# Transformer trunk with attention, gated delta-rule layers and feed-forward blocks

A Trainium2 kernel in Tile, and a series of changes to it. Each change is traced through the code, then its result is given.

The activations for 256 tokens stay in SBUF, and weights stream in by DMA and are split into high and low float32r parts. `dense` and `dense_tok` multiply these chunk by chunk on the tensor engine into PSUM accumulators from `dps` or `mps`. After each chunk, except the last one of a `dense` given `each`, `tick` advances every background generator by one `yield`, so small work such as `keys`, `invert`, `levels` and `group` is traced between the large matmuls. Tile derives the semaphores from tile accesses and gives out slots by tag; `issue_after` and manual dependencies add scheduling edges. The feed-forward `down` saves products by combining blocks in pairs, with mixed activations kept in pieces of `self.hs`.

## The inputs

The reference program's inputs, by name, type and shape:

~~~text
x: float32 [1, 256, 2048]
mixer_norm: float32 [2, 2048]
ffn_norm: float32 [2, 2048]
diff_w_qkv: float32 [1, 2048, 6144]
diff_q_norm: float32 [1, 128]
diff_k_norm: float32 [1, 128]
diff_lambda_q1: float32 [1, 128]
diff_lambda_k1: float32 [1, 128]
diff_lambda_q2: float32 [1, 128]
diff_lambda_k2: float32 [1, 128]
diff_subln: float32 [1, 256]
diff_w_o: float32 [1, 2048, 2048]
gdn_w_in: float32 [1, 2048, 12352]
gdn_conv_w: float32 [1, 4, 8192]
gdn_A_log: float32 [1, 32]
gdn_dt_bias: float32 [1, 32]
gdn_norm: float32 [1, 128]
gdn_w_out: float32 [1, 4096, 2048]
ffn_w_up: float32 [2, 2048, 11008]
ffn_conv_w: float32 [2, 3, 11008]
ffn_conv_b: float32 [2, 11008]
ffn_w_down: float32 [2, 5504, 2048]
~~~

## The kernel

This version passes the check below. Parts that the changes do not touch are left out, as marked.

~~~python
import math
from collections import deque
from contextlib import ExitStack
import concourse.bass as bass
import concourse.tile as tile
from concourse import mybir
F32 = mybir.dt.float32
I32 = mybir.dt.int32
F32R = mybir.dt.float32r
AF = mybir.ActivationFunctionType
ALU = mybir.AluOpType
AX = mybir.AxisListType
PSUM = bass.MemoryType.PSUM
DATA = mybir.DependencyInfo(mybir.DependencyClass.Sync, mybir.DependencyReason.DATA)
P = 128
T = 256
D = 2048
KD = D // P
EPS = 1e-6
ROOT = float(0x5f3759df)
CK = 4
WARM = 7
NPAIR = 6
GAP = 4, 3
HEAD = 7, 4
TAIL = 4, 8
LNEXP = "natural_log_exp_and_others"
class Trunk:
    def __init__(self, ctx, tc):
        self.tc, self.nc = tc, tc.nc
        nc = self.nc
        self.bg = deque()
        self.cp = ctx.enter_context(tc.tile_pool(name="cp", bufs=1))
        self.wp = ctx.enter_context(tc.tile_pool(name="wp", bufs=2))
        self.sp = ctx.enter_context(tc.tile_pool(name="sp", bufs=2))
        self.dps = ctx.enter_context(tc.tile_pool(name="dps", bufs=2, space=PSUM))
        self.dr = ctx.enter_context(tc.tile_pool(name="dr", bufs=1, space=bass.MemoryType.DRAM))
        self.mps = ctx.enter_context(tc.tile_pool(name="mps", bufs=4, space=PSUM))
        self.ones = self.cp.tile([P, P], F32, tag="ones", name="ones")
        nc.vector.memset(self.ones, 1.0)
        self.eps = self.cp.tile([P, 1], F32, tag="eps", name="eps")
        nc.vector.memset(self.eps, EPS)
        self.gx = self.cp.tile([P, KD + KD * T], F32, tag="x", name="x")
        self.x = self.gx[:, KD:].rearrange("p (k t) -> p k t", t=T)
        self.hs = self.cp.tile([P, KD * 2 * T], F32R, tag="h", name="h")
        self.h = self.rows(self.hs, KD)
        self.onesr = self.cp.tile([P, P], F32R, tag="onesr", name="onesr")
        nc.vector.tensor_copy(self.onesr, self.ones)
        self.squares = []
        self.ss = None
        self.stat = False
        nc.scalar.preload_act_table_set(LNEXP)
    def rows(self, t, n):
        return [t[:, k * 2 * T:(k + 1) * 2 * T].rearrange("p (i t) -> p i t", i=2) for k in range(n)]
    def mp(self):
        return self.mps.tile([P, 512], F32, tag="mp", name="mp")
    def spawn(self, gen):
        self.bg.append(gen)
    def tick(self):
        for g in list(self.bg):
            if next(g, self) is self:
                self.bg.remove(g)
    def slots(self):
        return [self.wp.tile([P, CK * T], dt, tag=tag, name=tag, bufs=4)
                for tag, dt in (("raw", F32), ("whi", F32R), ("wlo", F32R))]
# ... lines 66 to 75 left out
    def chunks(self, kt, ck):
        return [(k, min(ck, kt - k)) for k in range(0, kt, ck)]
    def firsts(self):
        return [(k, 1) for k in range(4)] + self.chunks(KD, 2)[2:]
    def dense_two(self, w, acts, done):
        nc = self.nc
        ps = [self.banks(), self.banks()]
# ... lines 83 to 85 left out
        for (k0, nk), bs in parts:
# ... lines 87 to 91 left out
            if nk == 1 and k0 % 2 == 0:
                slots = self.slots()
            hi, lo = self.weights(ap, 1 if k0 else 2, slots if nk == 1 else None, k0 % 2 * 2 * T if nk == 1 else 0)
            for i, b in enumerate(bs):
                for c in range(2):
                    s = slice(i * T + c * P, i * T + (c + 1) * P)
                    for k in range(nk):
                        a = acts(k0 + k)
                        first, last = k0 + k == 0, k0 + k == KD - 1
                        nc.tensor.matmul(ps[b][:, c, :], hi[:, k, s], self.turns(a), start=first, stop=False)
                        nc.tensor.matmul(ps[b][:, c, :T], lo[:, k, s], self.turns(a[:, :1, :]), start=False, stop=last)
                if k0 == cut:
                    done[b](ps[b])
            self.tick()
    def banks(self):
        return self.dps.tile([P, 2, 2 * T], F32, tag="ps", name="ps")
    def dense(self, w, kt, acts, tiles=2, wide=True, each=None, apart=False):
        nc = self.nc
        ps = None if each or apart else self.banks()
        bank = [ps[:, c] if ps else self.mp() for c in range(tiles)]
        n = 2 * T if wide else T
        for k0, nk in self.chunks(kt, CK):
            hi, lo = self.weights(w[:, k0:k0 + nk, :])
            steps = [(k, c) for k in range(nk) for c in range(tiles)]
            if k0 + nk == kt:
                if each:
                    self.finish(bank, hi, lo, k0, nk, acts, each)
                    continue
                steps = [(k, c) for c in range(tiles) for k in range(nk)]
            for k, c in steps:
                a = acts(k0 + k)
                first, last = k0 + k == 0, k0 + k == kt - 1
                s = slice(c * P, (c + 1) * P)
                nc.tensor.matmul(bank[c][:, :n], hi[:, k, s], self.turns(a[:, :n // T, :]), start=first, stop=False)
                self.passed = nc.tensor.matmul(
                    bank[c][:, :T], lo[:, k, s], self.turns(a[:, :1, :]), start=False, stop=last and wide)
                if not wide:
                    self.passed = nc.tensor.matmul(
                        bank[c][:, :T], hi[:, k, s], self.turns(a[:, 1:, :]), start=False, stop=last)
            self.tick()
        return bank if apart else ps
    def finish(self, bank, hi, lo, k0, nk, acts, each):
        nc = self.nc
        for c in range(2):
            s = slice(c * P, (c + 1) * P)
            for k in range(nk):
                a = self.turns(acts(k0 + k))
                nc.tensor.matmul(bank[c], hi[:, k, s], a, start=False, stop=False)
                nc.tensor.matmul(bank[c][:, :T], lo[:, k, s], self.turns(acts(k0 + k)[:, :1, :]), start=False, stop=k == nk - 1)
            each(c, bank[c].unsqueeze(1))
    def turns(self, a):
        return a.rearrange("p i (q j) -> p i j q", q=2)
    def halves(self, ps):
        return [ps[:, :, i * T:(i + 1) * T].rearrange("p c (j q) -> p c q j", q=2) for i in range(2)]
    def merge(self, ps, u, pool=None, scaled=True):
        nc = self.nc
        n = u.shape[1]
        if isinstance(ps, list) and pool is None:
            for c in range(n):
                self.merge(ps[c].unsqueeze(1), u[:, c:c + 1])
            return
        if isinstance(ps, list):
            t = pool.tile([P, 2, T], F32, tag="mt", name="mt", bufs=2)
# ... lines 155 to 169 left out
        t = pool.tile([P, 2, T], F32, tag="mt", name="mt", bufs=2)[:, :n]
        nc.scalar.copy(t.rearrange(v, q=2), small)
        nc.vector.tensor_tensor(u.rearrange(v, q=2), main, t.rearrange(v, q=2), ALU.add)
        if scaled:
            self.scale(u)
    def scale(self, u):
        self.nc.vector.tensor_tensor(u, u, self.rstd.unsqueeze(1).to_broadcast([P, u.shape[1], T]), ALU.mult)
    def dense_tok(self, w, kt, acts):
        nc = self.nc
        ps = self.banks()
        for k0, nk in self.chunks(kt, CK // 2):
            hi, lo = self.weights(w[:, k0:k0 + nk, :])
            for k in range(nk):
                a = acts(k0 + k)
                first, last = k0 + k == 0, k0 + k == kt - 1
                for c in range(2):
                    ah, al = (a[:, i, c * P:(c + 1) * P] for i in range(2))
                    wh, wl = self.turns(hi[:, k:k + 1, :]), self.turns(lo[:, k:k + 1, :])
                    nc.tensor.matmul(ps[:, c, :], ah, wh, start=first, stop=False)
                    nc.tensor.matmul(ps[:, c, :], ah, wl, start=False, stop=False)
                    self.passed = nc.tensor.matmul(ps[:, c, :], al, wh, start=False, stop=last)
            self.tick()
        return ps
    def h_acts(self, k):
        return self.h[k]
# ... lines 195 to 201 left out
    def add_squares(self):
        nc = self.nc
        for k in self.squares:
            if self.ss is None:
                self.ss = self.sp.tile([P, T], F32, tag="ss", name="ss", bufs=1)
                nc.scalar.square(self.ss, self.x[:, k, :])
                continue
            sq = self.sp.tile([P, T], F32, tag="sq", name="sq", bufs=2)
# ... lines 210 to 212 left out
    def first_squares(self, pool):
        nc = self.nc
        s2 = pool.tile([P, 2, T], F32, tag="s2", name="s2")
        for k in range(0, KD, 2):
            q2 = s2 if k == 0 else pool.tile([P, 2, T], F32, tag="sq", name="q2", bufs=2)
# ... lines 218 to 223 left out
        self.ss = self.sp.tile([P, T], F32, tag="ss", name="ss", bufs=1)
        nc.vector.tensor_tensor(self.ss, s2[:, 0, :], s2[:, 1, :], ALU.add)
        self.squares = []
    def norm_stat(self, wait=1, pool=None):
        nc = self.nc
        r = self.sp.tile([P, T + 2], F32, tag="rstd", name="rstd", bufs=1)
# ... lines 230 to 243 left out
        m = self.sp.tile([P, T + 2], F32, tag="sq", name="ms", bufs=2)
        nc.vector.tensor_scalar(m, ps[:, :T + 2], 1.0 / D, EPS, ALU.mult, ALU.add)
        with self.lnexp(last):
            self.root = nc.scalar.activation(r, m, AF.Ln)
            nc.scalar.activation(r, r, AF.Exp, scale=-0.5)
        nc.vector.tensor_tensor(m, m, r, ALU.mult)
        nc.vector.tensor_tensor(m, m, r, ALU.mult)
# ... lines 251 to 253 left out
    def lnexp(self, inst):
        p = self.nc.scalar.preload_act_table_set(LNEXP)
        self.tc.add_manual_dep(p.ins, inst.ins.name, DATA)
        return self.tc.issue_after(p.ins)
    def conv(self, out, u, taps, bias):
        nc = self.nc
        n = len(taps)
        if bias is None:
            nc.scalar.mul(out, u, taps[n - 1])
        else:
            nc.scalar.activation(out, u, AF.Identity, bias=bias, scale=taps[n - 1])
        for j in range(1, n):
            nc.vector.scalar_tensor_tensor(
                out[:, j:], u[:, :T - j], taps[n - 1 - j], out[:, j:], ALU.mult, ALU.add)
    def rsqrt(self, out, ps, n):
        nc = self.nc
        nc.scalar.activation(out, ps, AF.Ln, bias=self.eps, scale=1.0 / n)
        return nc.scalar.activation(out, out, AF.Exp, scale=-0.5)
    def root_steps(self, pool, s, scale):
        nc = self.nc
        m, y, u = (pool.tile(list(s.shape), F32, tag=f"rt{i}", name="rt", bufs=2) for i in range(3))
        nc.vector.tensor_scalar(m, s, scale, EPS, ALU.mult, ALU.add)
        nc.vector.tensor_scalar(y.bitcast(I32), m.bitcast(I32), -0.5, ROOT, ALU.mult, ALU.add)
        for _ in range(3):
            nc.gpsimd.tensor_tensor(u, y, y, ALU.mult)
            nc.gpsimd.tensor_tensor(u, u, m, ALU.mult)
            nc.gpsimd.tensor_scalar(u, u, -0.5, 1.5, ALU.mult, ALU.add)
            nc.gpsimd.tensor_tensor(y, y, u, ALU.mult)
        return y
    def split(self, out, a):
        self.nc.scalar.copy(out[:, 0], a)
        return self.nc.vector.tensor_tensor(out[:, 1], a, out[:, 0].bitcast(F32), ALU.subtract)
    def total(self, out, parts):
        n = len(parts)
        for i, p in enumerate(parts):
            for j in range(2):
                last = self.nc.tensor.matmul(out, self.onesr, self.pairs(p[:, j]), start=i + j == 0, stop=i + j == n)
        return last
    def pairs(self, a):
        return a.rearrange("p c t -> p t c") if len(a.shape) == 3 else a.rearrange("p (c t) -> p t c", c=2)
    def apart(self, ps):
        return ps.rearrange("p (t c) -> p c t", c=2)
    def add_x(self, k, n, ps, wide=True):
        x = self.x[:, k:k + n, :].rearrange("p c (q j) -> p c q j", q=2)
        for part in self.halves(ps)[:1 + wide]:
            self.nc.vector.tensor_tensor(x, part, x, ALU.add)
    def add_out(self, blk, ps, done, wide=True):
        self.add_x(2 * blk, 2, ps, wide)
        if done:
            for c in range(2):
                done(2 * blk + c)
            self.add_squares()
    def project(self, w, kt, acts, done, final=False):
        n = KD // 2
        for b in range(n - final):
            self.add_out(b, self.dense(w[b], kt, acts), done)
        if final:
            def each(c, ps):
                self.add_x(KD - 2 + c, 1, ps)
                done(KD - 2 + c)
            self.dense(w[n - 1], kt, acts, each=each)
    def ffn(self, w_up, w_down, nj, cols_ap, ident_ap, done, final=False):
        nc = self.nc
        self.spawn(self.norm_stat())
        with self.tc.tile_pool(name="fp", bufs=1) as fp:
            ident = fp.tile([P, P], F32, tag="fident", name="fident")
            acts = self.rows(fp.tile([P, nj * 2 * T], F32R, tag="ac", name="ac"), nj)
            with self.tc.tile_pool(name="fu", bufs=1) as fu:
                cols = fu.tile([P, 8 * nj], F32, tag="fcols", name="fcols")
# ... lines 323 to 325 left out
                for j in range(nj):
                    ps = self.dense(w_up[j], KD, self.h_acts)
                    c = []
                    u = fu.tile([P, 2, T], F32, tag="u", name="u", bufs=2)
                    self.merge(ps, u, fu)
                    for half in range(2):
                        o = fu.tile([P, T], F32, tag=f"cv{half}", name="cv", bufs=2)
# ... lines 333 to 338 left out
            with self.tc.tile_pool(name="fd", bufs=1) as fd:
                self.down(fd, w_down, acts, NPAIR, ident, done, final)
    def triple(self, bank, a, w, first, last):
        nc = self.nc
        wh, wl = (x.rearrange("p (q j) -> p j q", q=2) for x in w)
        nc.tensor.matmul(bank, a[0], wh, start=first, stop=False)
        nc.tensor.matmul(bank, a[0], wl, start=False, stop=False)
        nc.tensor.matmul(bank, a[1], wh, start=False, stop=last)
    def down(self, fd, w, acts, npair, ident, done, final):
        nc = self.nc
        kt = len(acts)
        H = 2 * T
        sub, add = ALU.subtract, ALU.add
        pool = [self.hs[:, i * 4 * T:(i + 1) * 4 * T].rearrange("p (i n) -> p i n", i=2) for i in range(8)]
        def tok(k, t):
            return [acts[k][:, i, t * P:(t + 1) * P] for i in range(2)]
        def mixed(i, j):
            return [pool[i][:, p, j * P:(j + 1) * P] for p in range(2)]
        def mix(i):
            r, s = (fd.tile([P, 2 * T], F32, tag="V", name=name, bufs=3 + (not final)) for name in ("ar", "as"))
# ... lines 359 to 369 left out
        def mixes():
            for i in range(npair):
                yield from mix(i)
        def split(out, raw):
            nc.scalar.copy(out[0], raw)
            return nc.vector.tensor_tensor(out[1], raw, out[0].bitcast(F32), sub)
        def raws(b, k):
            t = self.wp.tile([P, CK * T], F32, tag="raw", name="raw", bufs=4)
            nc.sync.dma_start(t, w[b, :, k, :])
            return t
        def parts():
            return [self.wp.tile([P, CK * T], F32R, tag=tag, name=tag, bufs=4) for tag in ("whi", "wlo")]
        def cut(p, f):
            return [t[:, f * H:(f + 1) * H] for t in p]
        carry = []
        stages = mixes()
        for b in range(2):
# ... lines 387 to 404 left out
            for n, step in enumerate(steps):
                if isinstance(step, list):
                    ws = []
                    for k in step:
                        raw, p = raws(b, k), parts()
                        low = split(p, raw)
                        ws.append(p)
                    for f in range(2):
                        for t in range(2):
                            for k, p in zip(step, ws):
                                self.triple(d[f][t], tok(k, t), cut(p, f), k == plain[0], False)
                    if final and n < 2:
                        if n == 0:
                            vs = [[None] * 2 for _ in range(2)]
                        for t in range(2):
                            p = self.mp()
                            for j in range(4):
                                nc.tensor.transpose(p[:, j * P:(j + 1) * P],
                                                    self.x[:, 8 * b + 4 * n + j, t * P:(t + 1) * P], ident)
                            vs[t][n] = fd.tile([P, H], F32, tag="X", name="xt", bufs=4)
                            nc.scalar.copy(vs[t][n], p)
                    if b == 0 and n > 0:
                        with self.tc.issue_after(low.ins):
                            next(stages, None)
                    self.tick()
                    continue
                i = step
                first, last = i == 0, i == npair - 1
                if first:
                    wb = e + [self.mp() for _ in range(2)] if apart else [self.mp() for _ in range(4)]
                ra, rb = raws(b, 2 * i), raws(b, 2 * i + 1)
                rc = fd.tile([P, CK * T], F32, tag="wt", name="wt", bufs=1)
                pa, pb, pc = parts(), parts(), parts()
                pd = [pool[6 + i % 2][:, j] for j in range(2)]
                b11, b12, b21, b22, t1, t2 = ra[:, :H], ra[:, H:], rb[:, :H], rb[:, H:], rc[:, :H], rc[:, H:]
                nc.vector.tensor_tensor(t1, b12, b11, sub)
# ... lines 441 to 444 left out
                split(pa, ra)
                self.triple(wb[0], tok(2 * i, 0), cut(pa, 0), first, last)
                self.triple(wb[3], mixed(i, 2), cut(pa, 1), first, last)
                nc.vector.tensor_tensor(t2, b22, t1, sub)
                split(pc, rc)
                self.triple(wb[1], mixed(i, 0), cut(pc, 0), first, last)
                self.triple(wb[2], mixed(i, 1), cut(pc, 1), first, last)
                nc.vector.tensor_tensor(b21, b21, t2, sub)
                split(pd, b21)
                self.triple(d[0][1], tok(2 * i + 1, 1), pd, False, False)
                self.tick()
                if last:
                    p1, p5, p6, p7 = wb
                    if final:
                        u = fd.tile([P, H], F32, tag="V", name="v", bufs=3 + (not final))
# ... lines 460 to 469 left out
                    va, vb, vc, vd = (fd.tile([P, H], F32, tag="V", name="v", bufs=3 + (not final)) for _ in range(4))
# ... lines 471 to 478 left out
            def back(b, f, vs):
# ... lines 480 to 487 left out
                if b:
                    for k in range(k0, k0 + 4):
                        done(k)
                        if k % 2:
                            self.add_squares()
                            yield
            def late():
                for k in range(8):
                    done(k)
                    if k % 2:
                        self.add_squares()
                        yield
            for f in range(2):
                for k0 in rest[-tail::2]:
                    raw = self.wp.tile([P, CK * T], F32, tag="raw", name="raw", bufs=4)
# ... lines 503 to 529 left out
    def attention(self, w_first, w_qk, w_v, w_o, nh, dist_ap, ident_ap, qg, kg, lvec, sub, start, done, lambda_init):
        nc, mp = self.nc, self.mp
        with self.tc.tile_pool(name="at", bufs=1) as at:
            self.spawn(self.norm_stat(8, at))
            qgs = at.tile([P, 1], F32, tag="qgs", name="qgs")
            subs = at.tile([P, 2], F32, tag="subs", name="subs")
            lp = at.tile([P, 2], F32, tag="lp", name="lp")
            nlam = at.tile([P, 1], F32, tag="nlam", name="nlam")
            dist = at.tile([P, 384], F32, tag="dist", name="dist")
            ident = at.tile([P, P], F32, tag="ident", name="ident")
# ... lines 540 to 557 left out
            def squares(r):
                sq = at.tile([P, 2, T], F32, tag="sq", name="sq", bufs=2)
                nc.scalar.square(sq, r)
                sp = at.tile([P, 2, 2, T], F32R, tag="sqp", name="sqp", bufs=3)
                self.split(sp, sq)
                return sp
            def normed(ps, gain):
                r = at.tile([P, 2, T], F32, tag="qkr", name="qkr", bufs=3)
                self.merge(ps, r, at, False)
                qn = at.tile([P, 2, T], F32, tag="qkn", name="qkn", bufs=4)
                def finish():
                    self.scale(r)
                    return squares(r)
                sq = finish() if self.stat else None
                def go(sq):
# ... lines 573 to 578 left out
                    ri = at.tile([P, 2, T], F32, tag="ri", name="ri", bufs=2)
# ... lines 580 to 582 left out
            def weigh(h, qn, kn, go, aT):
# ... lines 584 to 586 left out
                l = at.tile([P, 2, 2], F32, tag="l", name="l", bufs=2)
                pr = []
                for s in range(2):
# ... lines 590 to 592 left out
                    t = at.tile([P, 384], F32, tag="sc", name="sc", bufs=4)
                    nc.vector.scalar_tensor_tensor(t, dist, -slope, sc[:, :384], ALU.mult, ALU.add)
                    nm = at.tile([P, 2], F32, tag="nm", name="nm", bufs=4)
# ... lines 596 to 613 left out
            def values(h, vh, vl, v1, aT):
                ap = at.tile([P, 2, T], F32R, tag="qkn", name="ap", bufs=4)
# ... lines 616 to 628 left out
                ri = at.tile([P, 2, T], F32, tag="ri", name="ori", bufs=2)
                self.rsqrt(ri[:, 0, :].rearrange("p (c t) -> p c t", c=2), self.apart(pn[:, :T]), 2 * P)
                for e in range(2):
                    on = at.tile([P, T], F32, tag="on", name="on", bufs=2)
                    nc.vector.scalar_tensor_tensor(
                        on, po[:, e * T:(e + 1) * T], subs[:, e:e + 1], ri[:, 0, :], ALU.mult, ALU.mult)
                    ac = at.tile([P, 2, T], F32R, tag=f"ac{h}_{e}", name="ac")
# ... lines 636 to 638 left out
            for h in range(nh):
# ... lines 640 to 650 left out
                aT = at.tile([P, 384], F32, tag=f"aT{h}", name="aT")
                self.spawn(weigh(h, qn, kn, go, aT))
                aTs.append(aT)
            for h in range(0, nh, 2):
                pv = self.dense_tok(w_v[h // 2], KD, self.h_acts)
                v1 = at.tile([P, 2 * T], F32, tag="v", name="v", bufs=2)
                v0 = at.tile([P, 2, 2 * T], F32R, tag="sqp", name="v0", bufs=3)
# ... lines 658 to 661 left out
                for i in range(2):
                    s = slice(i * T, (i + 1) * T)
                    self.spawn(values(h + i, v0[:, 0, s], v0[:, 1, s], v1[:, s], aTs[h + i]))
            self.project(w_o, 2 * nh, lambda k: self.await_(outs, k), done)
    def await_(self, items, k):
        while len(items) <= k:
            self.tick()
        return items[k]
    def gdn(self, w_gate, w_in, w_z, w_out, nb, hb, gate_ap, const_ap, conv_col, ng, done):
# ... lines 671 to 675 left out
        with tc.tile_pool(name="gd", bufs=1) as gd:
            self.spawn(self.norm_stat())
            con = gd.tile([P, T], F32, tag="con", name="con")
            nc.sync.dma_start(con, const_ap[:, :T])
            ident, mask = con[:, :P], con[:, P:]
            early = gd.tile([P, 2 * T], F32, tag="qs", name="early", bufs=2)
            nc.sync.dma_start(early[:, :P], const_ap[:, T:])
            gp = gd.tile([P, 2, nv], F32, tag="gp", name="gp")
            nc.sync.dma_start(gp, gate_ap)
            TTs, Tas = [], []
            for i in range(2):
                TTs.append(gd.tile([P, 2 * gv, P], F32, tag=f"TT{i}", name="TT"))
                Tas.append(gd.tile([P, 2 * gv, 64], F32, tag=f"Ta{i}", name="Ta"))
                nc.gpsimd.memset(TTs[i], 0.0)
                nc.gpsimd.memset(Tas[i][:64], 0.0)
            quad = [slice(32 * s, 32 * s + 32) for s in range(4)]
            flat = "p i c -> p (i c)"
            nl = 4 * hb
            half = gd.tile([P, 2], F32, tag="half", name="half")
            gates, lows, roots = {}, [], []
            def lin(w, wide, apart=False):
                ps = self.dense(w, KD, self.h_acts, wide=wide, apart=apart)
                u = gd.tile([P, 2, T], F32, tag="u", name="u", bufs=1)
                if wide:
                    main, small = self.halves(ps)
                    uv = u.rearrange("p c (q j) -> p c q j", q=2)
                    nc.scalar.copy(uv, small)
                    nc.vector.tensor_tensor(uv, main, uv, ALU.add)
                    self.scale(u)
                else:
                    self.merge(ps, u)
                return u
            def convs(u, tiles):
                c = gd.tile([P, 2, T], F32, tag="cv", name="cv", bufs=4)
                for i in range(2):
                    self.conv(c[:, i, :], u[:, i, :], [conv_col(t, tiles[i]) for t in range(4)], None)
                if roots:
                    with tc.issue_after(roots[-1].ins):
                        nc.scalar.activation(c, c, AF.Silu)
                else:
                    nc.scalar.activation(c, c, AF.Silu)
                return c
            def keys(hq, c, cc, b0, res):
                sq = gd.tile([P, 2, T], F32, tag="qs", name="qs", bufs=2)
                nc.scalar.square(sq, c)
                sp = gd.tile([P, 2, 2, T], F32R, tag="qp", name="qp", bufs=1)
                lows.append(self.split(sp, sq))
                def fetch():
                    d = gd.tile([P, 2, 384], F32, tag="lt", name="lt", bufs=hb)
                    nc.sync.dma_start(d, gates["rows"][2 * hq:2 * hq + 2, :].unsqueeze(0).to_broadcast([P, 2, 384]))
                    return d
                d = fetch() if "rows" in gates else None
                for _ in range(3):
                    yield
                while "rows" not in gates:
                    yield
                if d is None:
                    d = fetch()
                    yield
                    yield
                    yield
                gc = gates["col"]
                dv = d[:, :, :T].rearrange("p v (t c) -> p v t c", t=2)
                m4 = mask.unsqueeze(1).unsqueeze(1).to_broadcast([P, 2, 2, P])
                pn = mp()
                with tc.issue_after(self.passed.ins):
                    sums = self.total(pn, [sp])
                while len(lows) < 2:
                    yield
                with tc.issue_after(lows[max(hq, 1)].ins):
                    nc.vector.tensor_tensor(dv, dv, m4, ALU.add)
                with self.lnexp(sums):
                    roots.append(self.rsqrt(sq, self.apart(pn), 1))
                    for v in range(2):
                        for t, s in ((1, d[:, v, :P]), (0, d[:, v, P:])):
                            nc.scalar.activation(s, s, AF.Exp, bias=gc[:, t, 2 * hq + v:2 * hq + v + 1])
                nc.vector.tensor_tensor(c, c, sq, ALU.mult)
                q, k = c[:, 0, :], c[:, 1, :]
                for _ in range(3):
                    yield
                prods = []
                for r in (k, q):
                    p = mp()
                    with tc.issue_after(self.passed.ins):
                        nc.tensor.matmul(p[:, :P], k[:, P:], r[:, P:], start=True, stop=True)
                        nc.tensor.matmul(p[:, P:384], k[:, :P], r, start=True, stop=True)
                    prods.append(p)
                lt = d
                qkt = gd.tile([P, 2, 384], F32, tag="qkt", name="qkt", bufs=hb)
                for v in range(2):
                    nc.vector.scalar_tensor_tensor(
                        qkt[:, v], prods[1][:, :384], P ** -0.5, d[:, v], ALU.mult, ALU.mult)
                    nc.vector.tensor_tensor(lt[:, v], prods[0][:, :384], d[:, v], ALU.mult)
                for v in range(2):
                    b = b0 + v
                    lv = lt[:, v, :T].rearrange("p (t c) -> p t c", t=2)
                    for r in quad:
                        nc.gpsimd.tensor_copy(
                            cc[r, :, 2 * b:2 * b + 2].rearrange("p c t -> p t c"), lv[r, :, r])
                    res.append((lt[:, v], qkt[:, v]))
            def invert(b, cc, lqs, inv):
                while not lqs:
                    yield
                if b == 0:
                    with tc.issue_after(lows[1].ins):
                        nc.vector.tensor_reduce(half, ident.rearrange("p (q a c) -> p a q c", q=4, a=2), AX.XY, ALU.add)
                t = gd.tile([P, 32, 16], F32, tag="Ti", name="Ti")
                nc.gpsimd.memset(t, 0.0)
                for a in range(2):
                    nc.gpsimd.tensor_copy(t.rearrange(flat)[:, 16 * a::33], half[:, a:a + 1].to_broadcast([P, 16]))
                while len(lqs) < 2 * hb:
                    yield
                x = gd.tile([P, 32, 32], F32, tag="X", name="X")
                nc.vector.transpose(x, cc.unsqueeze(2).to_broadcast([P, 32, 2, nl]))
                for j in range(31):
                    m, n = 31 - j, j // 2 + 1
                    tmp = gd.tile([P, T], F32, tag="tmp", name="tmp", bufs=1)
                    w = tmp[:, :m * n].rearrange("p (i c) -> p i c", c=n)
                    nc.vector.tensor_tensor(
                        w, x[:, j + 1:, j:j + 1].to_broadcast([P, m, n]),
                        t[:, j:j + 1, :n].to_broadcast([P, m, n]), ALU.mult)
                    nc.vector.tensor_tensor(t[:, j + 1:, :n], t[:, j + 1:, :n], w, ALU.subtract)
                    if j % 3:
                        yield
                tcc = gd.tile([P, nl, 32], F32, tag="tcc", name="tcc")
                nc.vector.transpose(tcc.rearrange("p m (c a) -> p c a m", a=2), t.rearrange("p i c -> p c i"))
                ttc = gd.tile([P, nl, 32], F32, tag="ttc", name="ttc")
                nc.vector.transpose(ttc.rearrange(flat), tcc.rearrange(flat))
                inv += [ttc, tcc]
            def levels(lqs, inv, gs, done):
                while len(inv) < 2:
                    yield
                yield
                yield
                ttc, tcc = inv
                nm = 2 * gv
                def small(n):
                    return mp()[:, :nm * n].rearrange("p (m c) -> p m c", m=nm)
                def left(g, m):
                    return lqs[gv * g + m // 2][0][:, P * (m % 2):P * (m % 2) + P]
                pcs = []
                for g in gs:
                    ms = slice(nm * g, nm * g + nm)
                    for s in (1, 3, 0, 2):
                        nc.gpsimd.tensor_copy(TTs[g][quad[s], :, quad[s]], ttc[quad[s], ms, :])
                    pp = small(32)
                    for m in range(nm):
                        for s in (0, 2):
                            nc.tensor.matmul(pp[quad[s + 1], m, :], left(g, m)[quad[s], quad[s + 1]],
                                             tcc[quad[s], nm * g + m, :], start=True, stop=True)
                    pc = gd.tile([P, nm, 32], F32, tag="pc", name="pc", bufs=2)
                    nc.vector.tensor_copy(pc[quad[1]], pp[quad[1]])
                    nc.scalar.copy(pc[quad[3]], pp[quad[3]])
                    pcs.append(pc)
                yield
                for g in gs:
                    TT, Ta, pc = TTs[g], Tas[g], pcs[g]
                    for s in range(2):
                        nc.gpsimd.tensor_copy(Ta[quad[s], :, quad[s]], tcc[quad[s], nm * g:nm * g + nm, :])
                    px, py = small(32), small(32)
                    for m in range(nm):
                        for s in (2, 0):
                            nc.tensor.matmul(px[quad[s], m, :], pc[quad[s + 1], m, :], ttc[quad[s + 1], nm * g + m, :],
                                             start=True, stop=True)
                        nc.tensor.matmul(py[quad[1], m, :], ttc[quad[1], nm * g + m, :], pc[quad[1], m, :],
                                         start=True, stop=True)
                    nc.vector.tensor_scalar(Ta[quad[1], :, quad[0]], py[quad[1]], -1.0, None, ALU.mult)
                    for s in (0, 2):
                        nc.scalar.mul(TT[quad[s], :, quad[s + 1]], px[quad[s]], -1.0)
                yield
                for g in [*gs, len(gs)]:
                    up, low = g in gs, g > 0
                    pq = small(64) if up else None
                    pz = small(64) if low else None
                    for m in range(nm):
                        if low:
                            nc.tensor.matmul(pz[:64, m, :], Tas[g - 1][64:, m, :], TTs[g - 1][64:, m, 64:],
                                             start=True, stop=True)
                        if up:
                            nc.tensor.matmul(pq[64:, m, :], left(g, m)[:64, 64:], Tas[g][:64, m, :],
                                             start=True, stop=True)
                    if up:
                        nc.vector.tensor_copy(Tas[g][64:], pq[64:])
                    if low:
                        nc.vector.tensor_scalar(TTs[g - 1][:64, :, 64:], pz[:64], -1.0, None, ALU.mult)
                        done.append(g - 1)
                    yield
            def to_tokens(c, vt, g, ready):
                yield
                yield
                p = mp()
                for t in range(2):
                    for i in range(2):
                        nc.tensor.transpose(p[:, (2 * t + i) * P:(2 * t + i + 1) * P], c[:, i, t * P:(t + 1) * P], ident)
                nc.scalar.copy(vt[:, :, g:g + 2, :], p.rearrange("p (t v c) -> p t v c", t=2, v=2))
                ready.append(g)
            def group(gi, gr, lqs, done, vt, ready, zts, acts):
                TT = TTs[gi]
                n = 2 * len(gr)
                while gi not in done or len(ready) < len(gr):
                    yield
                sub = lqs[2 * gr[0]:2 * gr[-1] + 2]
                yield
                def prod(terms):
                    p = mp().rearrange("p (v c) -> p v c", c=P)
                    for v in range(n):
                        for i, (l, r) in enumerate(terms):
                            nc.tensor.matmul(p[:, v, :], l(v), r[:, v, :], start=i == 0, stop=i == len(terms) - 1)
                    return p[:, :n, :]
                w0 = gd.tile([P, gv, P], F32, tag="w0", name="w0", bufs=1)
                w1, r1 = vt[:, 0], vt[:, 1]
                nc.scalar.copy(w0[:, :n, :], prod([(lambda v: TT[:, 2 * v + 1, :], vt[:, 0])]))
                yield
                yield
# ... lines 890 to 894 left out
                s = gd.tile([P, 2, gv], F32, tag="os", name="os", bufs=2)
                os = []
                for t in range(2):
                    if t == 0:
                        o = prod([(lambda v: sub[v][1][:, P:T], w0)])
                    else:
                        yield
                        yield
                        o = prod([(lambda v: sub[v][1][:, T:], w0), (lambda v: sub[v][1][:, :P], w1)])
                    sq = gd.tile([P, gv, P], F32, tag="qs", name="osq", bufs=2)
                    nc.scalar.square(sq[:, :n, :], o)
                    nc.vector.tensor_reduce(s[:, t, :n], sq[:, :n, :], AX.X, ALU.add)
                    os.append(o)
                s = self.root_steps(gd, s, 1.0 / P)
                yield
                while gi not in zts:
                    yield
                ys = []
                for t in range(2):
                    y = zts[gi][:, t]
                    for v in range(n):
                        nc.vector.scalar_tensor_tensor(
                            y[:, v, :], os[t][:, v, :], s[:, t, v:v + 1], y[:, v, :], ALU.mult, ALU.mult)
                    ys.append(y)
                yield
                yield
                yield
                for v0 in range(0, n, 2):
                    p = mp()
                    for i in range(2):
                        for t in range(2):
                            a = i * T + t * P
                            nc.tensor.transpose(p[:, a:a + P], ys[t][:, v0 + i, :], ident)
                    oc = gd.tile([P, 2, 2, T], F32R, tag="oc", name="oc", bufs=hb)
                    pv = p.rearrange("p (v t) -> p v t", v=2)
                    nc.scalar.mul(oc[:, :, 0, :], pv, ng)
                    nc.vector.scalar_tensor_tensor(
                        oc[:, :, 1, :], pv, ng, oc[:, :, 0, :].bitcast(F32), ALU.mult, ALU.subtract)
                    acts += [oc[:, i] for i in range(2)]
            def out(b, acts):
                for blk in range(KD // 2):
                    wide = True
                    ps = self.dense(w_out[b * (KD // 2) + blk], 2 * hb, lambda k: self.await_(acts, k), wide=wide)
                    self.add_out(blk, ps, done if b == nb - 1 else None, wide)
            pg = self.dense(w_gate, KD, self.h_acts, tiles=1, wide=False)
            self.spawn(self.gates(gd, pg, nv, gp, ident, early, gates))
            pend = None
            for b in range(nb):
                heads = range(b * hb, (b + 1) * hb)
                cc = gd.tile([P, 32, nl], F32, tag="Cc", name="Cc")
                lqs, inv, solved, acts, zts = [], [], [], [], {}
                groups = [range(i, i + gh) for i in range(0, hb, gh)]
                plan = [("k", i) for i in range(hb)] + [("v", 0)] + [("z", g) for g in range(len(groups))]
                for op, i in plan + [("v", i) for i in range(1, hb)]:
                    if op == "k":
                        hq = heads[i]
                        c = convs(lin(w_in[hq * 2], 0 < b < nb - 1, hq == 1), (hq, nq + hq))
                        self.spawn(keys(hq, c, cc, 2 * i, lqs))
                        if i == hb - 1:
                            self.spawn(invert(b, cc, lqs, inv))
                            self.spawn(levels(lqs, inv, range(len(groups)), solved))
                    elif op == "z":
                        gr = groups[i]
                        zt = zts[i] = gd.tile([P, 2, gv, P], F32, tag="vz", name="zt", bufs=4)
                        ps = self.dense_tok(w_z[heads[gr[0]] // 2], KD, self.h_acts)
                        for t in range(2):
                            nc.scalar.activation(zt[:, t].rearrange(flat), ps[:, t, :], AF.Silu,
                                                 scale=self.rstdc[:, t:t + 1])
                    else:
                        gi = i // gh
                        gr = groups[gi]
                        if i == gr[0]:
                            vt = gd.tile([P, 2, gv, P], F32, tag="vz", name="vt", bufs=4)
                            ready = []
                            self.spawn(group(gi, gr, lqs, solved, vt, ready, zts, acts))
                        hq = heads[i]
                        c = convs(lin(w_in[hq * 2 + 1], True),
                                  (2 * nq + 2 * hq, 2 * nq + 2 * hq + 1))
                        self.spawn(to_tokens(c, vt, 2 * (i - gr[0]), ready))
                if pend:
                    out(*pend)
                pend = (b, acts)
            out(*pend)
    def gates(self, gd, pg, nv, gp, ident, early, res):
        nc, mp = self.nc, self.mp
        triu, rows = early[:, :P], early[:nv, P:]
        t0 = gd.tile([P, 4, 2, 64], F32, tag="vz", name="gt0", bufs=4)
        t1 = gd.tile([P, 4, 2, 64], F32, tag="vz", name="gt1", bufs=4)
        y, e, s, r, q = [t[:, :, :2 * nv] for t in (t0[:, 0], t0[:, 1], t0[:, 2], t0[:, 3], t1[:, 0])]
        w = t1[:, 1:3].rearrange("p a t c -> p a (t c)")
        lin = gd.tile([P, T], F32, tag="tmp", name="glin", bufs=1)
        self.merge(pg, lin.unsqueeze(1))
        for _ in range(4):
            yield
        pt = mp()[:, :4 * nv].rearrange("p (t h) -> p t h", t=2)
        with self.tc.issue_after(self.passed.ins):
            for t in range(2):
                nc.tensor.transpose(pt[:, t, :], lin[:2 * nv, t * P:(t + 1) * P], ident[:2 * nv, :2 * nv])
# ... lines 993 to 1007 left out
        a = gd.tile([P, nv], F32, tag="ga", name="ga")
# ... lines 1009 to 1020 left out
        col = gd.tile([P, 2, nv], F32, tag="gc", name="gc")
# ... lines 1022 to 1028 left out
        res["rows"] = self.dr.tile([nv, 384], F32, tag="grow", name="grow")
        nc.sync.dma_start(res["rows"], rows)
        res["col"] = col
NH = 8
NJ = 43
NQ = 16
NB, HB = 4, 4
NV = 2 * NQ
def _tiles(a):
    return a.reshape(-1, P).T
# ... lines 1039 to 1050 left out
    def blocks(w, kt, starts):
        w = w.reshape(kt, P, -1)
        return np.stack([np.concatenate([w[:, :, a:a + n] for a, n in s], 2) for s in starts]).transpose(0, 2, 1, 3)
    def pairs(n):
        return [[(T * i, T)] for i in range(n)]
# ... lines 1056 to 1078 left out
    def turned(w):
        return w.reshape(*w.shape[:-1], T, 2).swapaxes(-1, -2).reshape(w.shape)
    def halves(w):
        return turned(w.reshape(*w.shape[:-1], 2, 2 * T)).reshape(w.shape)
# ... lines 1083 to 1105 left out
def trunk_kernel(tc, a, out):
    nc = tc.nc
    with ExitStack() as ctx:
        t = Trunk(ctx, tc)
        n = a["cols"].shape[1]
        cols = t.cp.tile([P, n], F32, tag="cols", name="cols")
        parts = t.chunks(KD, 2)
        def load():
            if parts:
                k, n = parts.pop(0)
                s = slice(KD + k * T if k else 0, KD + (k + n) * T)
                nc.sync.dma_start(t.gx[:, s], a["x"][:, s])
# ... lines 1118 to 1122 left out
        def take(n):
            pos[0] += n
            return cols[:, pos[0] - n:pos[0]]
        def one(c, i):
            return c[:, i:i + 1]
# ... lines 1128 to 1130 left out
        def then(gain, layer):
            return lambda k: t.norm_tile(k, one(gain, layer * KD + k))
# ... lines 1133 to 1150 left out
def kernel(**inputs):
# ... lines 1152 to 1155 left out
    aps = {k: nc.dram_tensor(k, v.shape, mybir.dt.from_np(v.dtype), kind="ExternalInput").ap()
           for k, v in arrays.items()}
    out = nc.dram_tensor("out", (2, P, D), F32, kind="ExternalOutput").ap()
# ... lines 1159 to 1163 left out
~~~

## The check

Each version is built for the chip and then run in the instruction-level simulator with its race detector on. The run must end, and the outputs must be finite and agree with the reference within bounds. A version can fail by a data race (a PSUM bank conflict among them), a semaphore race, a deadlock, NaN or inf, wrong values, a read of memory that it has not written, or a refusal by the build. The simulator fills memory that was never written with NaN and refuses most reads of bytes that still belong to an earlier tile. Tile gives a tile its slot at its first write; tiles of one tag take their slots in the order in which the code first writes them, while other ready work may be reordered; a deadlock over slots is found when the kernel is built.

## Change 1, to the kernel above

~~~diff
--- before.py
+++ after.py
@@ -715,7 +715,7 @@
                 else:
                     nc.scalar.activation(c, c, AF.Silu)
                 return c
-            def keys(hq, c, cc, b0, res):
+            def keys(hq, c, cc, b0, res, gate):
                 sq = gd.tile([P, 2, T], F32, tag="qs", name="qs", bufs=2)
                 nc.scalar.square(sq, c)
                 sp = gd.tile([P, 2, 2, T], F32R, tag="qp", name="qp", bufs=1)
@@ -744,7 +744,7 @@
                     yield
                 with tc.issue_after(lows[max(hq, 1)].ins):
                     nc.vector.tensor_tensor(dv, dv, m4, ALU.add)
-                with self.lnexp(sums):
+                with tc.issue_after((gate[0] if gate else lows[hq]).ins), self.lnexp(sums):
                     roots.append(self.rsqrt(sq, self.apart(pn), 1))
                     for v in range(2):
                         for t, s in ((1, d[:, v, :P]), (0, d[:, v, P:])):
@@ -942,14 +942,14 @@
             for b in range(nb):
                 heads = range(b * hb, (b + 1) * hb)
                 cc = gd.tile([P, 32, nl], F32, tag="Cc", name="Cc")
-                lqs, inv, solved, acts, zts = [], [], [], [], {}
+                lqs, inv, solved, acts, zts, gate = [], [], [], [], {}, []
                 groups = [range(i, i + gh) for i in range(0, hb, gh)]
                 plan = [("k", i) for i in range(hb)] + [("v", 0)] + [("z", g) for g in range(len(groups))]
                 for op, i in plan + [("v", i) for i in range(1, hb)]:
                     if op == "k":
                         hq = heads[i]
                         c = convs(lin(w_in[hq * 2], 0 < b < nb - 1, hq == 1), (hq, nq + hq))
-                        self.spawn(keys(hq, c, cc, 2 * i, lqs))
+                        self.spawn(keys(hq, c, cc, 2 * i, lqs, gate if i == hb - 1 else None))
                         if i == hb - 1:
                             self.spawn(invert(b, cc, lqs, inv))
                             self.spawn(levels(lqs, inv, range(len(groups)), solved))
@@ -958,8 +958,9 @@
                         zt = zts[i] = gd.tile([P, 2, gv, P], F32, tag="vz", name="zt", bufs=4)
                         ps = self.dense_tok(w_z[heads[gr[0]] // 2], KD, self.h_acts)
                         for t in range(2):
-                            nc.scalar.activation(zt[:, t].rearrange(flat), ps[:, t, :], AF.Silu,
-                                                 scale=self.rstdc[:, t:t + 1])
+                            done_z = nc.scalar.activation(zt[:, t].rearrange(flat), ps[:, t, :], AF.Silu,
+                                                          scale=self.rstdc[:, t:t + 1])
+                        gate.append(done_z)
                     else:
                         gi = i // gh
                         gr = groups[gi]
~~~

The change makes the last head of each batch issue its Ln and Exp work in `keys` behind the second Silu of z 0 when `gate` is filled, and all other cases behind `lows[hq]`. Two things are to be checked: whether the instruction given to `issue_after` is already traced on every path, and whether that Silu can complete without any slot that `pn`, `sq` or `d` holds meanwhile.

`keys` appends to `lows` on its first tick, and heads are spawned in the order of `hq`, so `lows[hq]` is the head's own entry, already traced. With `rows` present, three `yield`s follow, and the last head reaches the new line on its fourth tick. Those ticks are the four chunks of the `("v", 0)` dense; `gate.append(done_z)` comes after eight more in `dense_tok`. So `gate` is empty and `lows[hq]`, a vector instruction, is taken. `issue_after` binds only instructions on that engine, and the block traces only scalar ones, so nothing is reordered.

If `rows` came so late, in the first batch, that `gate` were filled, `gate[0]` would have been traced earlier. That Silu reads `ps` from `dps` and `self.rstdc` and writes `zt` in `vz`, while `pn` lies in `mps`, `sq` in `qs` and `d` in `lt`. `gt0`, `gt1`, the first `vt` and this `zt` are four tiles for four `vz` slots. The Silu therefore needs nothing that `keys` holds, and the edge points from traced work to later work.

Verdict: it passes the check.

Result: the version passed the check.

## Change 2, on top of change 1

~~~diff
--- before.py
+++ after.py
@@ -737,6 +737,8 @@
                 gc = gates["col"]
                 dv = d[:, :, :T].rearrange("p v (t c) -> p v t c", t=2)
                 m4 = mask.unsqueeze(1).unsqueeze(1).to_broadcast([P, 2, 2, P])
+                while gate is not None and not gate:
+                    yield
                 pn = mp()
                 with tc.issue_after(self.passed.ins):
                     sums = self.total(pn, [sp])
@@ -744,7 +746,7 @@
                     yield
                 with tc.issue_after(lows[max(hq, 1)].ins):
                     nc.vector.tensor_tensor(dv, dv, m4, ALU.add)
-                with tc.issue_after((gate[0] if gate else lows[hq]).ins), self.lnexp(sums):
+                with self.lnexp(sums):
                     roots.append(self.rsqrt(sq, self.apart(pn), 1))
                     for v in range(2):
                         for t, s in ((1, d[:, v, :P]), (0, d[:, v, P:])):
~~~

The change replaces the scheduling edge on the z Silu with a loop in which the last head's `keys` yields until `gate` is filled, before it takes `pn`. Two things are to be checked: whether `gate` is filled without anything that needs this head's entries in `lqs`, and whether `sp` in `qp` and `sq` in `qs` are read for the last time before later tiles need their slots.

`gate.append(done_z)` follows `dense_tok` for z 0, which reads `w_z` and no `lqs` entry. It stands after 16 + 4 + 8 = 28 ticks of the batch, so the loop ends. With `rows` present, `sp` and `sq` get their last reads on tick 29; the next head writes its own no sooner than tick 53. Both places hold.

The fault lies in `w0`, with `bufs=1`. `lqs` is full no sooner than tick 32. `invert` adds 20 yields, and `levels` appends 0 and 1 to `done` on consecutive ticks, no sooner than 57 and 58. Group 1's `ready` is full on tick 51, so the two groups run one tick apart.

Group 0 traces its second `o`, the last reader of its `w0`, two ticks after its first; group 1's first `o` falls between. Tag `mp` is first written in that order. Group 0's second `o` waits for group 1's first, which waits for group 1's `w0`, which waits for the slot that group 0's second `o` must release.

Verdict: it deadlocks.

Result: the version deadlocked.

~~~text
DeadlockException: Deadlock detected!
Tile Ti_14939 (needed by I-14940, InstMemset from kernel.py::785) is waiting for a slot of tag 'Ti' (without tag= or offset=, a tile's tag is its name) of pool 'gd' (bufs=1); all of that tag's slots are held by Ti_12809.
Tile w0_12455 (needed by I-12461, InstTensorCopy from kernel.py::889) is waiting for a slot of tag 'w0' (without tag= or offset=, a tile's tag is its name) of pool 'gd' (bufs=1); all of that tag's slots are held by w0_12426.
Tile lt_12569 (needed by I-12570, InstDMACopy from kernel.py::725) is waiting for a slot of tag 'lt' (without tag= or offset=, a tile's tag is its name) of pool 'gd' (bufs=4); all of that tag's slots are held by lt_10949, lt_11132, lt_12130, lt_12392.
[cut]
~~~

## Change 3, to the kernel above

~~~diff
--- before.py
+++ after.py
@@ -20,10 +20,10 @@
 ROOT = float(0x5f3759df)
 CK = 4
 WARM = 7
-NPAIR = 6
-GAP = 4, 3
+NPAIR = 7
+GAP = 3, 3
 HEAD = 7, 4
-TAIL = 4, 8
+TAIL = 4, 6
 LNEXP = "natural_log_exp_and_others"
 class Trunk:
     def __init__(self, ctx, tc):
~~~

The change raises `NPAIR` from 6 to 7 and lowers the first `GAP` entry and the second `TAIL` entry to 3 and 6. Two things are to be checked: whether every `pool` piece that `mixed(i, j)` reads holds what `mix(i)` wrote, given the pieces `pd` takes at `pool[6 + i % 2]`, and whether the new step lists cover each k tile once, with its mix stage already drawn.

`pool` cuts `self.hs` into eight pieces. `mixed(i, j)` reads `pool[i]`, so seven pairs use pieces 0 to 6. `pd` takes `pool[6 + i % 2]`, so `split(pd, b21)` fills both 512-column halves of `pool[6]` at pair steps 0, 2, 4 and 6 of each pass over `b`. `stages = mixes()` is made once, before that loop, and is drawn under `if b == 0 and n > 0`.

In the first pass, step 6 itself overwrites whatever mix 6 left in `pool[6]`. In the second pass steps 0, 2 and 4 overwrite it again, so `mixed(6, 2)`, `mixed(6, 0)` and `mixed(6, 1)` read step 4's split of `b21`. Three `triple` calls add those products to `wb[3]`, `wb[1]` and `wb[2]`.

The step lists come from lines not printed, but each pass needs pair step 6, since `last` is `i == npair - 1`. However the other k tiles are covered, `pool[6]` stays wrong. The pieces share one tile, so the accesses are ordered and no slot is refused: finite but wrong sums reach the output.

Verdict: it gives wrong values.

Result: the version gave wrong values.

~~~text
output 0 (1, 256, 2048): relative error 2.578e-01 (under 2e-2 is asked for); farthest at (0, 226, 1243): 27.485551834106445 for 8.435324668884277
~~~
